# A change to a kernel

A Trainium2 kernel in raw Bass. Each change is traced through the code before it is run; then its result is given, and at the end why.

## The inputs

From the reference program:

~~~python
D_MODEL = 1024
BATCH = 1
SEQ = 2048
DEPTH = 1
DEC_BATCH = 8
DEC_SEQ = 8
PAST_LEN = 16384
PAGE_SIZE = 128
N_MEM = 256
MIX_WIDTH = 2 * D_MODEL
ML_WIDTH = D_MODEL
ML_HEADS = 4
ML_HEAD_DIM = ML_WIDTH // ML_HEADS
CONV_CH = D_MODEL // 2
CONV_K = 3
XA_WIDTH = D_MODEL // 2
XA_HEADS = 4
XA_HEAD_DIM = XA_WIDTH // XA_HEADS
CHUNK = 64
EPS = 1e-6
IN_SIZES = [ML_WIDTH] * 5 + [ML_HEADS, ML_HEADS] + [CONV_CH] * 4 + [XA_WIDTH] * 2
IN_COLS = sum(IN_SIZES)
kernel_name = "hybrid_mlstm_shortconv_memxattn_step"
_drawn_inputs = setup_inputs
def setup_inputs(seed: int = 0) -> dict:
    key = jax.random.key(seed)
    ks = jax.random.split(key, 20)
    nrm = jax.random.normal
    f32 = jnp.float32
    x_prompt = nrm(ks[0], (BATCH, SEQ, D_MODEL), f32)
    x_sample = nrm(ks[1], (DEC_BATCH, DEC_SEQ, D_MODEL), f32)
    state_mlstm_C = 0.05 * nrm(ks[2], (DEPTH, DEC_BATCH, ML_HEADS, ML_HEAD_DIM, ML_HEAD_DIM), f32)
    state_mlstm_n = 0.5 * nrm(ks[3], (DEPTH, DEC_BATCH, ML_HEADS, ML_HEAD_DIM), f32)
    state_mlstm_m = jax.random.uniform(ks[4], (DEPTH, DEC_BATCH, ML_HEADS), f32, 0.0, 4.0)
    state_conv = 0.5 * nrm(ks[5], (DEPTH, DEC_BATCH, CONV_K - 1, CONV_CH), f32)
    cache_mem_k = nrm(ks[6], (DEPTH, DEC_BATCH, N_MEM, XA_HEADS, XA_HEAD_DIM), f32)
    cache_mem_v = nrm(ks[7], (DEPTH, DEC_BATCH, N_MEM, XA_HEADS, XA_HEAD_DIM), f32)
    mem_prompt = nrm(ks[8], (BATCH, N_MEM, D_MODEL), f32)
    g_norm = 1.0 + 0.05 * nrm(ks[9], (DEPTH, D_MODEL), f32)
    w_in = nrm(ks[10], (DEPTH, D_MODEL, IN_COLS), f32) * D_MODEL ** -0.5
    forget_bias = jnp.tile(jnp.linspace(3.0, 6.0, ML_HEADS, dtype=f32), (DEPTH, 1))
    b_if = jnp.concatenate([0.1 * nrm(ks[11], (DEPTH, ML_HEADS), f32),
                            forget_bias + 0.1 * nrm(ks[12], (DEPTH, ML_HEADS), f32)], axis=-1)
    g_head = 1.0 + 0.05 * nrm(ks[13], (DEPTH, ML_WIDTH), f32)
    conv_w = nrm(ks[14], (DEPTH, CONV_K, CONV_CH), f32) * CONV_K ** -0.5
    conv_b = 0.02 * nrm(ks[15], (DEPTH, CONV_CH), f32)
    g_mem = 1.0 + 0.05 * nrm(ks[16], (DEPTH, D_MODEL), f32)
    w_mem_kv = nrm(ks[17], (DEPTH, D_MODEL, 2 * XA_WIDTH), f32) * D_MODEL ** -0.5
    w_out = nrm(ks[18], (DEPTH, MIX_WIDTH, D_MODEL), f32) * MIX_WIDTH ** -0.5
    g_final = 1.0 + 0.05 * nrm(ks[19], (D_MODEL,), f32)
    return {"x_prompt": x_prompt, "x_sample": x_sample,
            "state_mlstm_C": state_mlstm_C, "state_mlstm_n": state_mlstm_n,
            "state_mlstm_m": state_mlstm_m, "state_conv": state_conv,
            "cache_mem_k": cache_mem_k, "cache_mem_v": cache_mem_v,
            "mem_prompt": mem_prompt,
            "g_norm": g_norm, "w_in": w_in, "b_if": b_if, "g_head": g_head,
            "conv_w": conv_w, "conv_b": conv_b, "g_mem": g_mem, "w_mem_kv": w_mem_kv,
            "w_out": w_out, "g_final": g_final}
def setup_inputs(seed=0):
    import zlib
    import numpy as np
    out = dict(_drawn_inputs(seed))
    spreads = {}
    factors = {'g_head': 2.912, 'conv_b': 8.0, 'cache_mem_k': 3.737, 'cache_mem_v': 2.917}
    for name, (base, spread) in spreads.items():
        noise = np.random.default_rng([zlib.crc32(name.encode()), seed]).standard_normal(out[name].shape)
        drawn = base * np.exp(spread * noise) if base else spread * noise
        out[name] = __import__('jax').numpy.asarray(drawn.astype(out[name].dtype))
    for name, factor in factors.items():
        out[name] = (out[name] * factor).astype(out[name].dtype)
    return out
~~~

## The kernel

This version passes the check below. Parts that the changes do not touch are left out, as marked.

~~~python
from contextlib import ExitStack
import concourse.bass as bass
from concourse import mybir
F32 = mybir.dt.float32
F32R = mybir.dt.float32r
ALU = mybir.AluOpType
ACT = mybir.ActivationFunctionType
AX = mybir.AxisListType
P = 128
D = 1024
KD = D // P
T = 2048
DB, DT = 8, 8
# ... lines 14 to 41 left out
def layer(nc, x_prompt, x_sample, st_C, st_n, st_m, st_conv, mem_k, mem_v, mem_prompt,
          g_norm, w_in, b_if, g_head, conv_w, conv_b, g_mem, w_mem_kv, w_out, g_final,
# ... lines 44 to 46 left out
    with ctx:
        S, X, M = (Semaphores(nc, stage) for stage in ("proj", "attend", "recur"))
        ctx.enter_context(nc.allow_non_contiguous_dma(reason="small states and gates change their layout"))
        def dram(name, shape):
            return nc.dram_tensor(name, shape, F32, kind="Internal").ap()
        def sb(c, name, shape, dt=F32, side="left"):
            return c.enter_context(nc.sbuf_tensor(name, shape, dt, side=side))
# ... lines 54 to 61 left out
        bank = [ctx.enter_context(nc.psum_tensor(f"bank{i}", [P, 512], F32)) for i in range(8)]
        ident = sb(ctx, "ident", [P, P])
        columns = gate_columns(lambda *a: sb(ctx, *a))
        def overlay(at, name, shape, dt=F32):
            with ExitStack() as c:
                if at:
                    sb(c, "to_" + name, [P, at // 4])
                return sb(c, name, shape, dt)
        last_y = overlay(0, "last_y", [P, 2, KM, P], F32R)
        raw = sb(ctx, "raw", [P, KD, 512])
# ... lines 72 to 76 left out
        yh, yl = (overlay(137216 + 4 * D * i, name, [P, KM, P], F32R) for i, name in enumerate(("out_yh", "out_yl")))
        block = ctx.enter_context(nc.Block())
        with ExitStack() as c01:
# ... lines 80 to 82 left out
            with ExitStack() as c:
                sb(c, "xl_front", [P, 28 * HALF - (SLOTS + 2) * D])
                rows = sb(c, "rows", [P, SLOTS, D])
                gm, junk = sb(c, "gm", [P, D]), sb(c, "junk", [P, D])
            xl = sb(c01, "xl", [P, 7, 4, HALF], F32R)
            with ExitStack() as c:
                project(nc, block, S, X, lambda *a: sb(c, *a), bank, ident, w, xf, convw, wstage, xh, xl, rows, gm, junk, raw, work, yh, yl,
                        columns, x_prompt, x_sample, g_norm, mem_prompt, g_mem, w_mem_kv, mk_prompt, mv_prompt, w_in, w_out, b_if,
# ... lines 91 to 97 left out
        late_w = tuple(overlay(4 * 4 * D * i, name, [P, 4, D], F32R) for i, name in enumerate(("x_wx_h", "x_wx_l")))
        res = overlay(46080, "x_res", [P, 2, D])
        attend(nc, block, S, X, overlay, bank, w, ident, raw, work, convw, area, nT, mask, smask, kv, late_w, res, yh, yl, wmh, wml,
               work[:, 2104:2112], mem_k, mem_v, mv_prompt, w_out, x_prompt, x_sample, st_n)
        recur(nc, block, X, M, overlay, bank, w, ident, raw, last_y, work, wide, syhl, area, nT, mask, smask, columns, late_w, res, yh, yl,
# ... lines 103 to 112 left out
def row_bcast(v, n):
    return v.partition_broadcast(n)
# ... lines 115 to 124 left out
    at = a - PASS * s
# ... lines 126 to 134 left out
NR = 8
SLOTS = 7
# ... lines 137 to 147 left out
def raw_pairs(raw):
    return raw.ap().rearrange("p k n -> p (k n)").rearrange("p (r k n) -> p r k n", r=2, k=KD)
def pair_weights(w_in, kind, i):
    rows = w_in[0].rearrange("(k p) n -> p k n", p=P)
    if kind in ("u", "cv"):
        first, second = {"u": (1, 2), "cv": (0, 3)}[kind]
        return [(slice(P * j, P * (j + 1)), rows[:, :, COL_CV + a * CC + P * i:COL_CV + a * CC + P * (i + 1)])
                for j, a in enumerate((first, second))]
    at = FIRST_COLUMN[kind] + 2 * P * i
    return [(slice(0, 2 * P), rows[:, :, at:at + 2 * P])]
# ... lines 158 to 186 left out
                self.posted.append(tuple(posts))
                continue
            loads[p] += 16 * len(pair_weights_count(kind))
            self.loaded.append(loads[p])
            self.stored.append([list(x) for x in stores][p])
            for n in stored_rows(kind):
                stores[p][n] += 16 * store_parts(s, kind, i)
            self.posted.append(tuple(posts))
            if kind in ("z", "zx"):
                posts[0] += 2
            elif kind in ("u", "cv"):
                posts[0] += 1
            pairs += 1
        self.stores = stores
        self.posts = posts[0]
def pair_weights_count(kind):
    return (0, 1) if kind in ("u", "cv") else (0,)
def store_parts(s, kind, i):
    if kind == "qk":
        return 1 if i < 4 else 5
    return (4 + (s == PASSES - 1)) if kind in ("v", "o") else 1
def stored_rows(kind):
    return {"u": (), "cv": (0,), "gate": ()}.get(kind, (0, 1))
COUNTS = Counts()
def project(nc, block, S, X, sb, bank, ident, w, xf, convw, wstage, xh, xl, rows, gmem, junk, raw, work, yh, yl, columns, x_prompt, x_sample,
# ... lines 212 to 218 stand in the diff
    snap = sb("snap", [P, 4, HALF])
    stage = sb("stage", [P, 2, 2, PASS])
    xin = sb("xin2", [P, D])
    gx = sb("gx2", [P, D])
    wkv = (*(stage[:, 0].rearrange("p a n -> p (a n)")[:, 0:D], stage[:, 1].rearrange("p a n -> p (a n)")[:, 0:D]),
           snap.ap().rearrange("p a n -> p (a n)")[:, 0:D])
    memT = work[:, 0:KD * NM].rearrange("p (k s) -> p k s", k=KD)
    kvs = work[:, 0:2048].rearrange("p (i n) -> p i n", i=4)
    mkT = xin[:, :].rearrange("p (h s) -> p h s", h=H)
    ss1, sd1, rs1 = (sb(n, [P, NR]) for n in ("ss1", "sd1", "rs1"))
    eps = sb("eps", [P, 1])
    ss = sb("ss2", [P, 6, 2])
    ms = sb("ms2", [P, 6])
    rs = sb("rs2", [P, 6])
    mhalf = sb("mhalf", [P, 1])
    gall = sb("gall", [P, 15, 8])
    graw, gd = gall[:, 0:KD], gall[:, KD:12]
    gate_weights = gall.ap().rearrange("p k n -> p (k n)")
    small = sb("small", [P, 88])
    cw = small[:, 8:20].rearrange("p (a j) -> p a j", a=3)
    cb = small[:, 20:24]
    cst = small[:, 24:88].rearrange("p (b w j) -> p b w j", b=DB, w=2)
    keep = sb("keep", [P, 4, 2])
    cnew = sb("cnew", [P, 1 + DB, 2, 4])
    us = sb("us", [P, DB, 10])
    bif = sb("bif", [P, 1])
    R96 = H * NT + H * DB
    gi, gf, gF, gt, gz, gw = (sb(n, [R96, P]) for n in ("gi", "gf", "gF", "gt", "gz", "gw"))
    gi2, gf2 = gF, gw
    gm = sb("gm1", [R96, 1])
    fl, gl, mn, mprev = (sb(n, [H, NT]) for n in ("fl", "gl", "mn", "mprev"))
    ut = work[:, 0:PASS + 2]
    yc = work[:, PASS + 2:2 * PASS + 2]
# ... lines 252 to 257 stand in the diff
    G = 2 * UNITS_A_PASS + 1
    CN = COUNTS
    LAST_U = JOBS.index((PASSES - 1, "u", 3))
    mkT0, q0, yc0 = (work[:, a:b].rearrange("p (h t) -> p h t", h=4) for a, b in WORK_PARTS)
    pr0 = wstage[:, :].rearrange("p (h t) -> p h t", h=H)
    mx0, nb0, sums0, rsum0 = (work[:, 2048 + H * i:2048 + H * (i + 1)] for i in range(4))
    def row_count(u):
        return P if u < 2 else ROW_TILES[0][u - 2][1]
    def moved(u):
        return sum(1 if x < 2 else len(pieces(0, x - 2)) for x in range(u + 1))
    def backs(u, kh):
        src = bank[2 * (u % 2) + kh].ap().rearrange("p (k n) -> p k n", k=4)
        if u < 2:
            return [(memT[:, 4 * kh:4 * kh + 4, u * P:(u + 1) * P], src)]
        return [(xf[:, HOME[half, kh], :, to:to + n], src[:, :, at:at + n]) for half, to, n, at in pieces(0, u - 2)]
    def place(q):
        return q % UNITS_A_PASS
    def source(q, b):
        r = wraw[:, CN.pair[q] % 2]
        return (r[:, 0:4, 0:P], wt[:, 0], wt[:, 1], r[:, 4:8, 0:P], r[:, 0:4, P:2 * P], r[:, 4:8, P:2 * P], wt[:, 2])[b]
    def next_block(q, i):
        return {0: (2, i - 4), 1: (2, i + 3)}.get(q, (q + 1, i))
    def halves(q, b):
        return wh[:, b], wl[:, b], wl[:, b]
    def made(q, b):
        return 4 * CN.pair[q] + {1: 1, 2: 2, 4: 3, 6: 4}.get(b, 0)
# ... lines 284 to 288 left out
        s, at = q // UNITS_A_PASS, place(q) - after
# ... lines 290 to 293 left out
        to, at = {"qk": (w["qk"], 2 * i), "z": (w["z"], 2 * i),
                  "qx": (w["xa"], 2 * i), "zx": (w["xa"], 4 + 2 * i), "cv": (w["yc"], i)}[kind]
# ... lines 296 to 300 left out
        to = w["vob"][("v", "o", "qk").index(kind), PASS // SQ * s:PASS // SQ * s + groups]
        for b in range(4):
            sp.dma_start(to[:, :, 4 * f + b, :].rearrange("g i j -> i g j"),
                         made[SQ * b:SQ * (b + 1), 0:SQ * groups].rearrange("p (g j) -> p g j", j=SQ)).then_inc(sem, 16)
        if s == PASSES - 1 and kind != "qk":
            sp.dma_start(w["vo"][8 * (kind == "o") + f], made[:, SQ * groups:PASS]).then_inc(sem, 16)
    def outputs(q):
        p = CN.pair[q] % 2
        return [[stage[:, p, n, HALF * half:HALF * (half + 1)] for half in range(2)] for n in range(2)]
    def before_write(eng, q, n):
        r = CN.pair[q]
        p = r % 2
        wait(eng, S[f"stored{p}{n}"], CN.stored[q][n])
        wait(eng, S["post"], CN.posted[q - 1][0] if q else 0)
    def turned_before(s, i):
        return sum(len(pieces(x + 1, j)) for x in range(s + 1) for j in range(6) if (x, j) < (s, i))
    @block.sync
    def _(sp):
        def load_rows(u):
            wait(sp, S["x_turned"], u - SLOTS + 1)
            wait(sp, S["rows_squared"], u - SLOTS + 1)
            src = mem_prompt[0, u * P:(u + 1) * P, :] if u < 2 else x_rows(x_prompt, x_sample, 0, u - 2)
            sp.dma_start(rows[:row_count(u), u % SLOTS, :], src).then_inc(S[f"rows_loaded{u % SLOTS}"], 16)
        def load_kv(k):
            wait(sp, S["wkv_used"], k - 2)
            sp.dma_start(wkv[k % 3], w_mem_kv[0, k * P:(k + 1) * P, :]).then_inc(S[f"wkv_loaded{k % 3}"], 16)
# ... lines 327 to 341 stand in the diff
        sp.dma_start(graw[:, :, :], w_in[0, :, COL_IF:COL_IF + 8].rearrange("(k p) n -> p k n", p=P)).then_inc(S["graw_loaded"], 16)
        sp.wait_ge(S["bif_zero"], 1)
        for half in range(2):
            sp.dma_start(bif[64 * half:64 * half + 8, :], b_if[0].rearrange("(a b) -> a b", b=1)).then_inc(S["bif_loaded"], 16)
        def load(q):
            if q >= N or JOBS[q][1] == "gate":
                return
            r = CN.pair[q]
            if r >= 2:
                old = [x for x in range(q) if JOBS[x][1] != "gate" and CN.pair[x] == r - 2][0]
                sp.wait_ge(S["w_low"], CN.block[old] + 7)
            for cols, src in pair_weights(w_in, *JOBS[q][1:]):
                sp.dma_start(wraw[:, r % 2, :, cols], src).then_inc(S[f"raw_loaded{r % 2}"], 16)
        def store(q):
            if q < 0:
                return
            if JOBS[q][1] == "gate":
                s = JOBS[q][0]
                sp.wait_ge(S["gate_evacuated"], s + 1)
                for j in range(4):
                    at = PASS * s + HALF * (j // 2)
                    sp.dma_start(w["gate"][8 * (j % 2):8 * (j % 2) + 8, at:at + HALF],
                                 gst[32 * j:32 * j + 8, :]).then_inc(S["gate_out"], 16)
                return
            kind, p = JOBS[q][1], CN.pair[q] % 2
            for n in stored_rows(kind)[::-1]:
# ... lines 368 to 397 left out
        def gate_chain(q):
# ... lines 399 to 436 left out
                        gate_stores[0] += 1
                if name == "a":
                    sp.dma_start(w["wc"].rearrange("(r a) -> r a", a=1), gf[:, P - 1:P]).then_inc(S["wc_stored"], 16)
            if at == 23:
                sp.wait_ge(S["wc_stored"], 16)
                sp.dma_start(columns["wcb"][:, :], row_bcast(w["wc"][0:H * NT], P)).then_inc(S["decay_loaded"], 16)
        def conv_states(q):
            if q == G + 21:
                sp.wait_ge(S["crow_ready"], 1)
                sp.dma_start(conv_prompt[0, 0].rearrange("w (j p) -> (w j) p", p=P), crow[0:8, :]).then_inc(S["conv_state_stored"], 16)
                sp.dma_start(conv_sample[0].rearrange("b w (j p) -> (b w j) p", p=P), crow[8:72, :]).then_inc(S["conv_state_stored"], 16)
        def conv_weight(q):
            k = (q - G - 1) // 6
            if q > G and (q - G) % 6 == 1 and k < 4:
                wait(sp, S["wc_low"], k)
                sp.dma_start(wstage[:, :], w_out[0, (KM + k) * P:(KM + k + 1) * P, :]).then_inc(S["wstage_loaded"], 16)
        def next_stage(q):
            if q == N - 2:
                sp.wait_ge(S["post"], CN.posts)
                sources = (w["mkT"], w["xa"][0:H, :, 0:P].rearrange("f p t -> p f t"), w["yc"][:, :, 0:P].rearrange("f p t -> p f t"))
                for (a, b), src in zip(WORK_PARTS, sources):
                    sp.dma_start(work[:, a:b].rearrange("p (h t) -> p h t", h=4), src).then_inc(X["first_inputs"], 16)
            if q >= N - 2:
                p = CN.pair[q] % 2
                sp.wait_ge(S["w_low"], CN.block[q] + 7)
# ... lines 462 to 467 stand in the diff
        sp.dma_start(srow[24:88, :], st_conv[0].rearrange("b w (j p) -> (b w j) p", p=P)).then_inc(S["small_loaded"], 16)
        for q in range(N):
            if q + 2 < N and q:
                load(q + 2)
            load_x(q)
            next_stage(q)
            store(q - 1)
            gate_chain(q)
            conv_states(q)
            conv_weight(q)
        def finish():
            store(N - 1)
            for p in range(2):
                for n in range(2):
                    sp.wait_ge(S[f"stored{p}{n}"], CN.stores[p][n] - (16 if p == CN.pair[N - 1] % 2 else 0))
            sp.wait_ge(S["conv_state_stored"], 2 * 16)
            sp.wait_ge(S["decay_loaded"], 16)
            sp.wait_ge(S["gate_stored"], 16 * gate_stores[0])
        finish()
    @block.gpsimd
    def _(pool):
        pool.memset(eps[:, :], EPS).then_inc(S["eps_ready"], 1)
        pool.memset(ident[:, :], 0.0).then_inc(S["ident_zero"], 1)
        pool.wait_ge(S["ident_zero"], 1)
        pool.affine_select(out=ident[:, :], in_=ident[:, :], compare_op=ALU.not_equal, fill=1.0, base=0,
# ... lines 493 to 558 left out
    def _(pe):
# ... lines 560 to 568 left out
        def gates(q):
# ... lines 570 to 574 left out
            for k in range(4):
                for j, (at, x) in enumerate(((0, A11), (4, A12), (0, S1), (KD, A22))):
# ... lines 577 to 579 left out
        def turn(q):
# ... lines 581 to 586 left out
            for k in range(KD):
                m = pe.transpose(bank[6 + k // 4][:, (k % 4) * P:(k % 4) * P + n], xin[:n, k * P:(k + 1) * P], ident[:n, :n])
            m.then_inc(S["x_turned2"], 1)
        def turn_columns(q):
            if q != G + 22:
                return
            pe.wait_ge(S["gate_ws_scaled"], 1)
            pe.wait_ge(S["gate_em"], 1)
            pe.wait_ge(S["gate_scanned"], 1)
            pe.wait_ge(S["gate_evacuated"], PASSES)
            for n, tile in enumerate((gi, gw, gt)):
                m = pe.transpose(bank[6][:, n * R96:(n + 1) * R96], tile[:, :], ident[:R96, :R96])
            for j in range(4):
                for n, tile in enumerate((gi, gw, gt)):
                    m = pe.matmul(bank[7][32 * j:32 * j + DT, 8 * n:8 * n + 8], tile[:, 0:DT],
                                  ident[:R96, H * NT:R96].rearrange("p (h i j) -> p j i h", h=H, i=2)[:, j], start=True,
                                  stop=True, skip_group_check=True)
            m.then_inc(S["columns_turned"], 1)
        def turn_small(q):
            if q != 2:
                return
            pe.wait_ge(S["small_loaded"], 64)
            pe.wait_ge(S["gate_evacuated"], 1)
            pe.transpose(bank[7][:, 0:88], srow, ident[:88, :88]).then_inc(S["small_turned"], 1)
        def turn_states(q):
            if q != G + 18:
                return
            pe.wait_ge(S["post"], CN.posted[LAST_U][0] + 1)
            pe.wait_ge(S["gate_evacuated"], PASSES)
            pe.transpose(bank[7][0:72, 0:P], cnew.ap().rearrange("p s w j -> p (s w j)"), ident[:, :]).then_inc(S["states_turned"], 1)
# ... lines 617 to 622 stand in the diff
                k, st = m // 2, m % 2
                pe.wait_ge(S[f"back{k // 4}"], st + 1)
                pe.wait_ge(S[f"wkv_loaded{k % 3}"], 16 * (k // 3 + 1))
                for kv in range(2):
                    last = pe.matmul(bank[4 + 2 * st + kv][:, :], memT[:, k, st * P:(st + 1) * P],
                                     wkv[k % 3][:, kv * 512:(kv + 1) * 512], start=(k == 0), stop=(k == KD - 1))
                if st:
                    last.then_inc(S["wkv_used"], 1)
            done[0] += steps
        for u in range(NR):
            n, p = row_count(u), u % 2
            if u < 2:
                pe.wait_ge(S[f"rows_loaded{u}"], 16)
            else:
                pe.wait_ge(S["rows_normed"], u - 1)
            if u >= 2:
                pe.wait_ge(S["back0"], moved(u - 2))
                pe.wait_ge(S["back1"], moved(u - 2))
            for k in range(KD):
                m = pe.transpose(bank[2 * p + k // 4][:, (k % 4) * P:(k % 4) * P + n],
# ... lines 643 to 650 stand in the diff
            pe.wait_ge(S["out_dve"], 3 * CN.pair[N - 1])
            for h in range(H):
                m = pe.matmul(bank[h // 2][:, (h % 2) * NM:(h % 2 + 1) * NM], q0[:, h, :], mkT0[:, h, :], start=True, stop=True)
                if h % 2:
                    m.then_inc(X["scores_summed"], 1)
        def turn_mem_keys():
            pe.wait_ge(S["kv_copied"], 4)
            for st in range(2):
                for h in range(H):
                    m = pe.transpose(bank[4 + st][:, h * P:(h + 1) * P], kvs[:, 2 * st, h * P:(h + 1) * P], ident[:, :])
                m.then_inc(S["key_turned"], 1)
        for q in range(N):
            if JOBS[q][1] == "gate":
                if q == 1:
                    turn_mem_keys()
                gates(q)
                continue
            if q == 2:
                pe.wait_ge(S["mkT_ready"], 2)
            r = CN.pair[q]
            b, g, h = (bank[3 * (r % 2) + x][:, 0:HALF] for x in range(3))
            wait(pe, S["snap"], 4 * (r - 1))
            product(q, 0, b, True)
            wait(pe, S["out_dve"], 3 * (r - 2) + 2 if r >= 2 else 0)
            product(q, 1, g, True)
# ... lines 676 to 691 left out
    def _(act):
        def w_high(q, b):
# ... lines 694 to 700 left out
            act.activation(halves(q, b)[0], source(q, b), ACT.Copy).then_inc(S["w_high"], 1)
        def x_high(q, b):
            if first_of_pass(q):
# ... lines 704 to 707 left out
                act.activation(xh[:, b], xf[:, b], ACT.Copy).then_inc(S["x_high"], 1)
        def evacuate(q, i):
# ... lines 710 to 713 left out
            if i in (0, 1, 2, 4):
# ... lines 715 to 720 left out
                act.activation(snap[:, n, :], g if n == 1 else b, ACT.Copy).then_inc(S["snap"], 1)
# ... lines 722 to 730 left out
        def tanh(q, n):
# ... lines 732 to 736 left out
            dst = thc[:, :] if kind == "cv" else th[n]
            act.activation(dst, stage[:, r % 2, n, :], ACT.Tanh, scale=0.5).then_inc(S["tanh_ready"], 1)
# ... lines 739 to 755 left out
        def gate_chain(q):
# ... lines 757 to 767 left out
            if at == 24:
                act.wait_ge(S["columns_turned"], 1)
                for n, name in enumerate(("gc", "wsc", "emc")):
                    act.activation(columns[name][:, :, :], bank[6][:, n * R96:n * R96 + H * NT].rearrange("p (h c) -> p h c", h=H),
                                   ACT.Copy).then_inc(S["columns_made"], 1)
                act.wait_ge(S["gate_set"], 7)
                for j in range(4):
                    rows = slice(32 * j, 32 * j + DT)
                    act.activation(columns["sg"][rows], bank[7][rows, 0:24].rearrange("p (n i h) -> p n i h", n=3, i=2),
                                   ACT.Copy).then_inc(S["columns_made"], 1)
        def small_back(q):
            if q == 3:
                act.wait_ge(S["small_turned"], 1)
                act.activation(small[:, :], bank[7][:, 0:88], ACT.Copy).then_inc(S["small_ready"], 1)
                act.activation(work[:, 2104:2112], bank[7][:, 0:8], ACT.Copy).then_inc(S["small_ready"], 1)
            if q == G + 19:
                act.wait_ge(S["states_turned"], 1)
                act.activation(crow, bank[7][0:72, 0:P], ACT.Copy).then_inc(S["crow_ready"], 1)
        def conv_weight(q):
            at = q - G - 4
            if at >= 0 and at % 6 == 0 and at // 6 < 4:
                k = at // 6
                act.wait_ge(S["wstage_loaded"], 16 * (k + 1))
                act.activation(wch[:, k, :], wstage[:, :], ACT.Copy).then_inc(S["wc_high"], 1)
# ... lines 792 to 795 left out
            s = q // UNITS_A_PASS
            n = ROW_TILES[s + 1][i][1]
            act.wait_ge(S["pool_set"], 2)
            act.wait_ge(S["x_loaded"], 16 * (6 * s + i + 1))
            wait(act, S["x_rstd"], 6 * s + i)
            done = turned_before(s, i)
            wait(act, S["x_back0"], done)
            wait(act, S["x_back1"], done)
            for half in range(2):
                act.activation(bank[6 + half][:n, :], xin[:n, 512 * half:512 * (half + 1)], ACT.Square,
                               accum_out=ss[:n, i, half:half + 1]).then_inc(S["x_squared"], 1)
        def back(q):
            i = turned_tile(q, BACKS)
            if i is None:
                return
            s = q // UNITS_A_PASS
            act.wait_ge(S["x_turned2"], 6 * s + i + 1)
            wait(act, S["x_high"], 7 * (s + 1) if s else 0)
            wait(act, S["x_low"], 7 * (s + 1))
            src = bank[6].ap().rearrange("p (k n) -> p k n", k=4)
            for half, to, n, at in pieces(s + 1, i):
                act.activation(xf[:, HOME[half, 0], :, to:to + n], src[:, :, at:at + n], ACT.Copy).then_inc(S["x_back0"], 1)
        def square_rows(u):
            n, c = row_count(u), slice(u, u + 1)
            act.wait_ge(S[f"rows_loaded{u % SLOTS}"], 16 * (u // SLOTS + 1))
            wait(act, S["rows_squared"], u)
# ... lines 822 to 831 stand in the diff
            else:
# ... lines 833 to 847 stand in the diff
        def memory_out(q, i):
            if q == 0 and i == 3:
                act.wait_ge(S["wkv_used"], KD)
                act.wait_ge(S["rstd_ready"], 2)
                for n in range(4):
                    act.activation(kvs[:, n, :], bank[4 + n][:, :], ACT.Copy, scale=rs1[:, n // 2:n // 2 + 1]).then_inc(S["kv_copied"], 1)
            if q == 0 and i in (3, 5):
                act.wait_ge(S["kv_copied"], 4)
                for n in (i - 3, i - 2):
                    st, kv = n // 2, n % 2
                    dst = (mk_prompt, mv_prompt)[kv][0, 0].rearrange("s h d -> s (h d)")[st * P:(st + 1) * P, :]
                    act.dma_start(dst, kvs[:, n, :]).then_inc(S["kv_stored"], 16)
            if q == 1 and i == 0:
                for st in range(2):
                    act.wait_ge(S["key_turned"], st + 1)
                    act.activation(mkT[:, :, st * P:(st + 1) * P], bank[4 + st].ap().rearrange("p (h s) -> p h s", h=H),
                                   ACT.Copy).then_inc(S["mkT_ready"], 1)
                act.wait_ge(S["mkT_ready"], 2)
                act.dma_start(w["mkT"], mkT).then_inc(S["mkT_stored"], 16)
        def next_stage(q, i):
            if q != N - 1:
                return
            if i == 1:
                act.wait_ge(X["first_inputs"], 48)
                act.activation(yh[:, 0:4, :], yc0, ACT.Copy).then_inc(X["cv_high"], 1)
            if i == 4:
# ... lines 874 to 878 left out
        for q in range(N):
            for i in range(7):
# ... lines 881 to 886 left out
                if i == 3:
                    small_back(q)
                    squares(q)
                    back(q)
# ... lines 891 to 898 left out
    def _(dve):
# ... lines 900 to 913 left out
        def evacuate(q, i):
# ... lines 915 to 919 left out
            out, src, add, n = {3: (c11, h, 0, 0), 5: (c12, g, 2, 1), 6: (c21, h, 3, 0)}[i]
# ... lines 921 to 923 left out
            dve.tensor_tensor(out, src, snap[:, add, :], ALU.add).then_inc(S["out_dve"], 1)
# ... lines 925 to 983 left out
        def gate_conv(q, part):
            p = CN.pair[q] % 2
            b, z = stage[:, p, 0, :], stage[:, p, 1, :]
            if part == 0:
                tanhs[0] += 1
                dve.wait_ge(S["tanh_ready"], tanhs[0])
                ch.step(dve.scalar_tensor_tensor(z, thc[:, :], 1.0, z, ALU.add, ALU.mult))
# ... lines 991 to 1055 left out
        def norm(q):
            i = turned_tile(q, NORMS)
            if i is None:
                return
            s = q // UNITS_A_PASS
            n = ROW_TILES[s + 1][i][1]
            if s == i == 0:
                dve.wait_ge(S["gain_loaded"], 16)
            dve.wait_ge(S["x_rstd"], 6 * s + i + 1)
            dve.scalar_tensor_tensor(xin[:n, :], xin[:n, :], rs[:n, i:i + 1], gx[:n, :], ALU.mult,
                                     ALU.mult).then_inc(S["x_normed"], 1)
        def back(q):
            i = turned_tile(q, BACKS)
            if i is None:
                return
            s = q // UNITS_A_PASS
            dve.wait_ge(S["x_turned2"], 6 * s + i + 1)
            dve.wait_ge(S["gates_summed"], s + 1)
            src = bank[7].ap().rearrange("p (k n) -> p k n", k=4)
            for half, to, n, at in pieces(s + 1, i):
                dve.tensor_copy(xf[:, HOME[half, 1], :, to:to + n], src[:, :, at:at + n]).then_inc(S["x_back1"], 1)
        for tile, value in ((gi, MASKED), (gf, 0.0), (gz, 0.0), (gi2, 0.0), (gf2, 0.0)):
            dve.memset(tile[:, :], value).then_inc(S["gate_set"], 1)
        dve.memset(columns["sg"][:, 0:2], 0.0).then_inc(S["gate_set"], 1)
        dve.memset(columns["sg"][:, 2:3], 1.0).then_inc(S["gate_set"], 1)
        def norm_rows(u):
            n, c = row_count(u), slice(u, u + 1)
            dve.wait_ge(S["std_ready"], u + 1)
            dve.reciprocal(rs1[:n, c], sd1[:n, c]).then_inc(S["rstd_ready"], 1)
# ... lines 1085 to 1105 stand in the diff
        def combine_rows(b):
            at = (S1, S2, S3, S4).index(b)
            if at:
                dve.wait_ge(S["s_ready"], at)
            else:
                dve.wait_ge(S["back0"], moved(NR - 1))
# ... lines 1112 to 1119 stand in the diff
                rows_back(u - 1)
        rows_back(NR - 1)
        combine_rows(S1)
        first_low(0)
        combine_rows(S2)
        combine_rows(S3)
        combine_rows(S4)
        w_low(0, 0)
        for b in range(1, 7):
            first_low(b)
            w_low(0, b)
        dve.wait_ge(S["graw_loaded"], 16)
        dve.wait_ge(S["gall_zero"], 1)
        dve.tensor_tensor(gd[:, :, :], graw[:, 4:8, :], graw[:, 0:4, :], ALU.subtract).then_inc(S["gd_ready"], 1)
        def next_stage(q, i):
            if q != N - 1:
                return
            if i == 2:
                dve.wait_ge(X["cv_high"], 1)
                dve.tensor_tensor(yl[:, 0:4, :], yc0, yh[:, 0:4, :].bitcast(F32), ALU.subtract).then_inc(X["cv_split"], 1)
            if i == 3:
                for n in range(2):
                    dve.wait_ge(X["scores_summed"], n + 1)
                    ch.step(dve.tensor_reduce(mx0[:, 2 * n:2 * n + 2], bank[n].ap().rearrange("p (h s) -> p h s", h=2),
                                              AX.X, ALU.max))
                ch.sync()
# ... lines 1146 to 1152 left out
        for q in range(N):
            for i in range(7):
# ... lines 1155 to 1160 left out
                if i == 3:
                    back(q)
# ... lines 1163 to 1184 left out
def load_rows(sp, w, name, tile, t, sem):
    sp.dma_start(tile, w[name][:, :, t * P:(t + 1) * P].rearrange("f p t -> p f t")).then_inc(sem, 16)
def attend(nc, block, before, S, overlay, bank, w, ident, raw, work, convw, area, nT, mask, smask, kv, late_w, res, yh, yl, wmh, wml, gh,
# ... lines 1188 to 1218 left out
    at = {job: n for n, job in enumerate(jobs)}
# ... lines 1220 to 1235 left out
    def _(sp):
# ... lines 1237 to 1248 left out
        def load_x(t):
            if t < TILES:
                wait(sp, S[f"acc_stored{t % 2}"], 16 * (t // 2))
                src = tile_rows(x_rows, t) if t < NT else x_smp
                sp.dma_start(res[0:width(t), t % 2, :], src).then_inc(S[f"x_loaded{t % 2}"], 16)
# ... lines 1254 to 1306 left out
    def _(pe):
# ... lines 1308 to 1330 left out
        def turn_p(n):
            pe.wait_ge(S["p_ready"], 4 * n + 4)
            wait(pe, S["pT_ready"], 2 * n)
            for g in range(4):
                for s in range(2):
                    m = pe.transpose(bank[TURN[g // 2]][:, (g % 2) * NM + s * P:(g % 2) * NM + (s + 1) * P],
                                     pr[:, g, s * P:(s + 1) * P], ident[:, :])
# ... lines 1338 to 1359 left out
        def turn_pv(i):
# ... lines 1361 to 1363 left out
            for j in range(4):
                m = pe.transpose(bank[SPARE][:, j * P:(j + 1) * P], pvs[:, j, :], ident[:, :])
            m.then_inc(S["s_pv_turned"], 1)
        def turn_n():
            pe.wait_ge(S["s_n_loaded"], 16)
            for d in range(2):
                m = pe.transpose(bank[SPARE][:, d * DB * H:(d + 1) * DB * H], nrow[:, d * P:(d + 1) * P],
                                 ident[:DB * H, :DB * H])
# ... lines 1372 to 1429 left out
    def _(act):
        def wx_high(k):
            act.wait_ge(S[f"wx_loaded{(k - 4) // 2}"], 32)
            act.activation(wxh[k], late_weights(raw)[:, k - 4, :], ACT.Copy).then_inc(S["wx_high"], 1)
        def conv_high(t):
            if t < TILES:
                wait(act, S[f"yc_loaded{t % 2}"], 16 * ((t + 1) // 2))
                wait(act, S["cv_used"], t)
                act.activation(yh[:, 0:4, 0:width(t)], yc[t % 2][:, :, 0:width(t)], ACT.Copy).then_inc(S["cv_high"], 1)
        def xa_high(t):
# ... lines 1440 to 1444 left out
            act.activation(yh[:, 4:8, 0:width(t)], xst[:, :, :] if t < NT else sy[:, :, :], ACT.Copy).then_inc(S["xa_high"], 1)
# ... lines 1446 to 1453 left out
        def p_back(n):
            wait(act, S["pv_summed"], sum(k == "t" for k, _ in jobs[:n]))
            wait(act, S["s_pv_summed"], sum(k == "s" for k, _ in jobs[:n]))
            for i in range(2):
                act.wait_ge(S["p_turned"], 2 * n + i + 1)
                act.activation(pT[:, 2 * i:2 * i + 2, :, :],
                               bank[TURN[i]].ap().rearrange("p (h s t) -> p h s t", h=2, s=2), ACT.Copy).then_inc(S["pT_ready"], 1)
# ... lines 1461 to 1469 left out
        def wm_high(k):
            if 0 <= k < KM:
# ... lines 1472 to 1474 left out
                act.activation(wmh[:, k, :], wst[k % 2], ACT.Copy, scale=gh[:, k:k + 1]).then_inc(S["wm_high"], 1)
# ... lines 1476 to 1486 left out
        for t in range(TILES):
# ... lines 1488 to 1496 left out
            for n in todo:
# ... lines 1498 to 1500 left out
                else:
# ... lines 1502 to 1504 left out
                    act.activation(pvs.rearrange("p j e -> p (j e)"), bank[PV][:, :], ACT.Copy).then_inc(S["s_pv_copied"], 1)
            if t == 0:
                load_keys(0)
                act.wait_ge(S["s_n_turned"], 1)
                act.activation(nT[:, :, :], bank[SPARE][:, 0:2 * DB * H].rearrange("p (d r) -> p d r", d=2),
                               ACT.Copy).then_inc(S["s_n_copied"], 1)
    @block.vector
    def _(dve):
# ... lines 1513 to 1533 left out
        def xa_low(t):
            dve.wait_ge(S["xa_high"], t + 1)
            src = xst[:, :, :] if t < NT else sy[:, :, :]
            dve.tensor_tensor(low(t, 4), src, yh[:, 4:8, 0:width(t)].bitcast(F32),
# ... lines 1538 to 1622 left out
def recur(nc, block, before, S, overlay, bank, w, ident, raw, last_y, work, wide, syhl, area, nT, mask, smask, columns, late_w, res, yh, yl,
# ... lines 1624 to 1714 left out
    def _(sp):
# ... lines 1716 to 1738 left out
        def gates(t):
            if 0 < t < NT:
                sp.wait_ge(S["y_split"], 2 * t)
                load_rows(sp, w, "z", z, t, S["z_loaded"])
# ... lines 1743 to 1761 left out
        load_rows(sp, w, "z", z, 0, S["z_loaded"])
# ... lines 1763 to 1781 left out
        sp.dma_start(gf[:, :], row_bcast(g_final, P)).then_inc(S["gf_loaded"], 16)
# ... lines 1783 to 1817 left out
    def _(pool):
        def ahead(t):
# ... lines 1820 to 1828 left out
            pool.tensor_tensor(nm[:, :, :], br[p][:, 0, :, :], mask[:, :].unsqueeze(1).broadcast_to([P, H, P]),
                               ALU.add).then_inc(S["nm_ready"], 1)
            for h in range(H if t else 0):
                wait(pool, S["num_summed"], 4 * (t - 1) + h + 1 if t >= 2 else 0)
                pool.tensor_tensor(qs[:, 2 * h:2 * h + 2, :], qk[:, p, 2 * h:2 * h + 2, :],
                                   br[p][:, 1, h, :].unsqueeze(1).broadcast_to([P, 2, P]),
                                   ALU.mult).then_inc(S["qs_ready"], 1)
        def ahead_unit(u):
# ... lines 1837 to 1841 left out
            pool.tensor_tensor(sqs[:, :, :], sq[:, p, :, :], sbr[:, p, 1, :].unsqueeze(1).broadcast_to([P, 2, SG]),
                               ALU.mult).then_inc(S["s_qs_ready"], 1)
        steps = [0]
        def power(ready, value, ss, ms, out, scale, done):
# ... lines 1846 to 1849 left out
            n = out.shape[1]
# ... lines 1851 to 1879 left out
    def _(pe):
        def turn_keys(t):
# ... lines 1882 to 1889 left out
            for i in range(8):
                m = pe.transpose(bank[1 + i // 4][:, (i % 4) * P:(i % 4 + 1) * P], qk[:, p, 8 + i, :], ident[:, :])
# ... lines 1892 to 1991 left out
        def unit_turn_vo(u):
# ... lines 1993 to 1995 left out
            for a in range(4):
                m = pe.transpose(bank[3][:, a * P:(a + 1) * P], svo[a], ident[:, :])
            m.then_inc(S["s_vo_turned"], 1)
        def turn_y(t):
# ... lines 2000 to 2003 left out
            for i in range(8):
                m = pe.transpose(bank[3 + i // 4][:, (i % 4) * P:(i % 4 + 1) * P],
                                 th[t % 2][:, i * P:(i + 1) * P], ident[:, :])
                if i % 4 == 3:
                    m.then_inc(S["y_turned"], 1)
        def turn_n():
            pe.wait_ge(S["C_updated"], updates_before(NT))
            pe.wait_ge(S["s_y_out"], 2 * UNITS)
            for d in range(2):
                m = pe.transpose(bank[SPARE][:DB * H, d * P:(d + 1) * P], nT[:, d, :], ident[:, :])
            m.then_inc(S["s_n_back"], 1)
        def unit_front(t, u):
# ... lines 2016 to 2019 left out
            for d in range(2):
                pe.transpose(bank[SPARE][:, d * P:(d + 1) * P], skp[:, p, d, :], ident[:, :])
# ... lines 2022 to 2041 left out
        def unit_turn_y(t, u):
            pe.wait_ge(S["s_y_ready"], u + 1)
            wait(pe, S["C_updated"], updates_before(t + 1))
            for d in range(2):
                m = pe.transpose(bank[SPARE][:, d * P:(d + 1) * P], so[:, u % 2, d * P:(d + 1) * P], ident[:, :])
# ... lines 2047 to 2100 left out
    def _(act):
# ... lines 2102 to 2107 left out
        def keys(t):
            if t >= NT:
                return
            if t >= SQUARES_FROM:
                act.wait_ge(S["keys_turned"], t - SQUARES_FROM + 1)
                for h in range(H):
                    act.activation(kw[t % 2][:, h, :], kw[t % 2][:, h, :], ACT.Copy, scale=wsc[:, h, t:t + 1]).then_inc(S["kw_ready"], 1)
# ... lines 2115 to 2117 left out
            for h in range(H):
                act.wait_ge(S["k_turned"], 2 * t + h // 2 + 1)
                act.activation(kw[t % 2][:, h, :], bank[1 + h // 2][:, (h % 2) * HD:(h % 2 + 1) * HD], ACT.Copy,
# ... lines 2121 to 2139 left out
        def unit_vo_back(u):
# ... lines 2141 to 2145 left out
            act.activation(sv[:, p, 0:HD], bank[3][:, 0:HD], ACT.Copy).then_inc(S["s_v_ready"], 1)
            act.activation(so[:, p, :], bank[3][:, HD:2 * HD], ACT.Tanh, scale=0.5).then_inc(S["s_vo_ready"], 1)
        def y_high(t):
# ... lines 2149 to 2155 left out
            for i in range(2):
                act.wait_ge(S["y_gated"], 2 * t + i + 1)
                act.activation(split_y(t)[0][:, 4 * i:4 * i + 4, :], z[:, 4 * i:4 * i + 4, :], ACT.Copy).then_inc(S["y_high"], 1)
# ... lines 2159 to 2161 left out
        def unit_front(u):
# ... lines 2163 to 2169 left out
            act.activation(skw[:, :, :], bank[SPARE][:, 0:2 * P].rearrange("p (d x) -> p d x", d=2), ACT.Copy,
# ... lines 2171 to 2204 left out
        act.activation(syh, sy, ACT.Copy).then_inc(S["s_y_high"], 1)
        act.wait_ge(S["s_n_back"], 1)
        act.activation(nrow[:, :], bank[SPARE][:DB * H, 0:HD], ACT.Copy).then_inc(S["s_n_out"], 1)
# ... lines 2208 to 2227 left out
    def _(dve):
# ... lines 2229 to 2333 left out
        def update(t, j):
            dve.wait_ge(S["dC_summed"], updates_before(t) + j + 1)
            if j == 8:
                (i, h), p = unit(back_of(t)), back_of(t) % 2
                n = sC[p][:, :, :, HD]
                ch.step(dve.tensor_tensor(n, n, swcb[:, h, 4 * i:4 * i + 4].unsqueeze(2).broadcast_to([P, 4, 2]), ALU.mult))
# ... lines 2340 to 2452 left out
        dve.tensor_tensor(fold, ident[:, 0:TS], ident[:, TS:P], ALU.add).then_inc(S["fold_set"], 1)
# ... lines 2454 to 2469 left out
_INS = ["x_prompt", "x_sample", "state_mlstm_C", "state_mlstm_n", "state_mlstm_m", "state_conv", "cache_mem_k",
        "cache_mem_v", "mem_prompt", "g_norm", "w_in", "b_if", "g_head", "conv_w", "conv_b", "g_mem", "w_mem_kv",
# ... lines 2472 to 2474 left out
def kernel(**inputs):
# ... lines 2476 to 2480 left out
    args = [nc.dram_tensor(n, a.shape, F32, kind="ExternalInput").ap() for n, a in arrays.items()]
    args += [nc.dram_tensor(f"out_{i}", s, F32, kind="ExternalOutput").ap() for i, s in enumerate(_OUTS)]
# ... lines 2483 to 2485 left out
~~~

## The check

Each version is built for the chip and then run in the instruction-level simulator with its race detector on. The run must end, and the outputs must be finite and agree with the reference within bounds. A version can fail by a data race, a semaphore race, a deadlock, NaN or inf, wrong values, a read of memory that it has not written, or a refusal by the build. The simulator fills memory that was never written with NaN and refuses most reads of bytes that still belong to an earlier tile.

## Change 1, to the kernel above

~~~diff
--- before.py
+++ after.py
@@ -212,7 +212,7 @@
             g_norm, mem_prompt, g_mem, w_mem_kv, mk_prompt, mv_prompt, w_in, w_out, b_if,
             g_head, conv_w, conv_b, st_conv, st_m, conv_prompt, conv_sample, m_prompt, m_sample):
     wch, wcl = convw[:, 0], convw[:, 1]
-    gcol = gmem[:, 0:KD]
+    gcol = gmem[:, 0:2 * KD]
     wraw = raw_pairs(raw)
     wt = sb("wt", [P, 3, 4, P])
     wh, wl = sb("wh", [P, 7, 4, P], F32R), sb("wl", [P, 7, 4, P], F32R)
@@ -252,6 +252,7 @@
     th = (work[:, 0:PASS], work[:, PASS + 2:2 * PASS + 2])
     thc = sb("thc", [P, PASS])
     crow = thc[0:72, 0:P]
+    grow = thc[0:2 * KD, 0:P]
     srow = gt[0:88, :]
     gst = work[:, 0:HALF]
     N = len(JOBS)
@@ -327,15 +328,12 @@
         load_rows(0)
         load_rows(1)
         load_kv(0)
+        load_kv(1)
         load_rows(2)
-        sp.dma_start(gx[:, :], row_bcast(g_norm[0], P)).then_inc(S["gain_loaded"], 16)
         load_rows(3)
-        load_rows(4)
-        load_kv(1)
-        load_rows(5)
-        load_rows(6)
         load_kv(2)
-        load_rows(7)
+        for u in range(4, NR):
+            load_rows(u)
         sp.dma_start(wraw[:, 0, :, :], pair_weights(w_in, *PAIRS[0])[0][1]).then_inc(S["raw_loaded0"], 16)
         for k in range(3, KD):
             load_kv(k)
@@ -462,6 +460,7 @@
                 for k in (2 * p, 2 * p + 1):
                     sp.dma_start(late_weights(raw)[:, k, :], w_out[0, (12 + k) * P:(13 + k) * P, :]).then_inc(X[f"wx_loaded{p}"], 16)
         load(2)
+        sp.dma_start(gx[:, :], row_bcast(g_norm[0], P)).then_inc(S["gain_loaded"], 16)
         sp.dma_start(srow[0:8, :], g_head[0].rearrange("(f p) -> f p", p=P)).then_inc(S["small_loaded"], 16)
         sp.dma_start(srow[8:20, :], conv_w[0].rearrange("a (j p) -> (a j) p", p=P)).then_inc(S["small_loaded"], 16)
         sp.dma_start(srow[20:24, :], conv_b[0].rearrange("(j p) -> j p", p=P)).then_inc(S["small_loaded"], 16)
@@ -617,6 +616,8 @@
         pe.wait_ge(S["ident_ready"], 1)
         for k in range(WARM):
             pe.transpose(bank[7][:, 0:P], ident[:, :], ident[:, :])
+        pe.wait_ge(S["gains_loaded"], 32)
+        pe.transpose(bank[7][:, 0:2 * KD], grow, ident[:2 * KD, :2 * KD]).then_inc(S["gains_turned"], 1)
         done = [0]
         def key_values(steps):
             for m in range(done[0], done[0] + steps):
@@ -643,8 +644,8 @@
                                  rows[:n, u % SLOTS, k * P:(k + 1) * P], ident[:n, :n])
             m.then_inc(S["x_turned"], 1)
             if u:
-                key_values(2 if u == 1 else 1)
-        key_values(2 * KD - NR)
+                key_values(3 if u == 1 else 1)
+        key_values(2 * KD - NR - 1)
         def first_scores():
             pe.wait_ge(X["first_inputs"], 48)
             pe.wait_ge(S["snap"], 4 * CN.pair[N - 1])
@@ -822,10 +823,6 @@
             act.activation(junk[:n, :], rows[:n, u % SLOTS, :], ACT.Square, accum_out=ss1[:n, c]).then_inc(S["rows_squared"], 1)
             act.wait_ge(S["rows_squared"], u + 1)
             act.activation(sd1[:n, c], ss1[:n, c], ACT.Sqrt, scale=1.0 / D, bias=eps[:n, :]).then_inc(S["std_ready"], 1)
-        def rows_back(u):
-            act.wait_ge(S["x_turned"], u + 1)
-            for dst, src in backs(u, 0):
-                act.activation(dst, src, ACT.Copy).then_inc(S["back0"], 1)
         def first_high(b):
             if b in (S1, S2, S3, S4):
                 act.wait_ge(S["s_ready"], {S1: 1, S2: 2, S3: 3, S4: 4}[b])
@@ -833,15 +830,13 @@
                 act.wait_ge(S["back0"], moved(NR - 1))
                 act.wait_ge(S["back1"], moved(NR - 1))
             act.activation(xh[:, b], xf[:, b], ACT.Copy).then_inc(S["x_high"], 1)
-        act.dma_start(gcol, g_mem[0].rearrange("(k p) -> p k", p=P)).then_inc(S["gm_loaded"], 16)
+        for n, g in enumerate((g_mem, g_norm)):
+            act.dma_start(grow[KD * n:KD * (n + 1), :], g[0].rearrange("(k p) -> k p", p=P)).then_inc(S["gains_loaded"], 16)
         act.wait_ge(S["eps_ready"], 1)
         act.activation(sd1[:, 0:1], eps[:, :], ACT.Sqrt).then_inc(S["sqrt_table"], 1)
         act.wait_ge(S["sqrt_table"], 1)
         for u in range(NR):
             square_rows(u)
-            if u > 2:
-                rows_back(u - 1)
-        rows_back(NR - 1)
         for b in range(7):
             first_high(b)
             w_high(0, b)
@@ -1085,21 +1080,15 @@
             if u < 2:
                 return
             dve.wait_ge(S["rstd_ready"], u + 1)
-            if u == 2:
-                dve.wait_ge(S["gain_loaded"], 16)
-            dve.scalar_tensor_tensor(rows[:n, u % SLOTS, :], rows[:n, u % SLOTS, :], rs1[:n, c], gx[:n, :],
-                                     ALU.mult, ALU.mult).then_inc(S["rows_normed"], 1)
-        def memory_back(u):
-            dve.wait_ge(S["x_turned"], u + 1)
-            dve.wait_ge(S["gm_loaded"], 16)
-            for kh in range(2):
-                (dst, src), = backs(u, kh)
-                dve.tensor_tensor(dst, src, gcol[:, 4 * kh:4 * kh + 4].unsqueeze(2).broadcast_to([P, 4, P]),
-                                  ALU.mult).then_inc(S[f"back{kh}"], 1)
+            dve.tensor_scalar(rows[:n, u % SLOTS, :], rows[:n, u % SLOTS, :], rs1[:n, c], None,
+                              ALU.mult).then_inc(S["rows_normed"], 1)
         def rows_back(u):
             dve.wait_ge(S["x_turned"], u + 1)
-            for dst, src in backs(u, 1):
-                dve.tensor_copy(dst, src).then_inc(S["back1"], 1)
+            for kh in range(2):
+                at = 4 * kh + KD * (u >= 2)
+                for dst, src in backs(u, kh):
+                    dve.tensor_tensor(dst, src, gcol[:, at:at + 4].unsqueeze(2).broadcast_to(src.shape),
+                                      ALU.mult).then_inc(S[f"back{kh}"], 1)
         def first_low(b):
             dve.wait_ge(S["x_high"], b + 1)
             dve.tensor_tensor(xl[:, b], xf[:, b], xh[:, b].bitcast(F32), ALU.subtract).then_inc(S["x_low"], 1)
@@ -1112,8 +1101,11 @@
                 dve.wait_ge(S["back1"], moved(NR - 1))
             first, second, op = ((S3, A22, ALU.add), (S1, A11, ALU.subtract), (A11, S3, ALU.subtract), (A12, S2, ALU.subtract))[at]
             dve.tensor_tensor(xf[:, b], xf[:, first], xf[:, second], op).then_inc(S["s_ready"], 1)
+        dve.wait_ge(S["gains_turned"], 1)
+        dve.tensor_copy(gcol, bank[7][:, 0:2 * KD]).then_inc(S["gains_ready"], 1)
+        dve.wait_ge(S["gains_ready"], 1)
         for u in range(2):
-            memory_back(u)
+            rows_back(u)
         for u in range(NR):
             norm_rows(u)
             if u > 2:
~~~

### Trace

1. The hunks in order.
 - `gcol` widens from `gmem[:, 0:8]` to `gmem[:, 0:16]`.
 - New `grow = thc[0:16, 0:P]`.
 - SP load order changes: kv 1 goes before rows 2, kv 2 goes after rows 3, and rows 4 to 7 follow. The `gx` load leaves this place.
 - The `gx` load is reissued after `load(2)`.
 - PE gains a wait `gains_loaded` >= 32 and a transpose of `grow` into bank 7, columns 0:16, incrementing `gains_turned`.
 - `key_values` becomes 3 at u=1 and `2 * KD - NR - 1` at the end.
 - ACT loses `rows_back`. Its `gcol` DMA becomes two DMAs into `grow`.
 - DVE `norm_rows` multiplies by `rs1` only. `memory_back` goes, and `rows_back` covers both halves and all units with a gain multiply.
 - DVE gains a copy of bank 7 into `gcol`, plus `gains_ready`.

2. Do the gains arrive in the right columns? The source `g[0].rearrange("(k p) -> k p", p=P)` gives row k, element p = g[128k+p]. `g_mem` fills rows 0:8 and `g_norm` fills rows 8:16. The transpose with `ident[:16, :16]` gives [128, 16], where column k at partition p is g[128k+p]. `backs(u, kh)` holds k blocks 4kh to 4kh+3. `at = 4 * kh + KD * (u >= 2)` gives 0 and 4 for u<2 and 8 and 12 for u>=2. u<2 is the memory and the rest is x. The columns match.

3. Is `grow` written before it is read? Each of the two DMAs adds 16 and PE waits for 32, the full total, so an early partial count cannot pass it. The Trainium skill's page on DMA says only the full count means that the data landed, and 32 is that count for both together. `thc` has its own allocation. Its printed later writers are the ACT tanh and `crow`. ACT reaches them after `first_high` waits on `back0`, which follows DVE's `gains_turned` wait, so the PE read is finished. This closes.

4. Bank 7: who else touches columns 0:16? The warm transposes come first on PE, and the Trainium skill's TensorE page says that MATMULs complete in program order. DVE waits `gains_turned` >= 1 and then copies. PE's next bank 7 write is `key_values` with st=1, kv=1, i.e. m=1, at u=1, after `pe.wait_ge(S["back0"], 2)`. DVE issues its second `back0` increment only after `dve.wait_ge(S["gains_ready"], 1)`, so the read is over. Meanwhile PE writes banks 0 to 3. There is no collision.

5. Is `gcol` visible to the DVE multiply? `gains_ready` is incremented by the copy and waited on by DVE itself before `rows_back(0)`. The same-engine hazard is fenced.

6. Does the `gcol` area overlap something now live longer? `xl_front`, `rows`, `gm` and `junk` sum to 28*HALF floats, which is exactly `xl`. So `gcol` lies under `xl`. `gcol` is now read until `rows_back(7)`. The first `xl` writes are `first_low`, first called after `combine_rows(S1)`, which waits `back0` and `back1` >= `moved(NR - 1)`. Every multiply has completed by then. The last `rows` reads by PE are covered by `x_turned` >= 8 in `rows_back(7)`. The `junk` writes are covered by `std_ready` >= 8. This closes.

7. Counts of `back0` and `back1`. Each unit increments each by its number of pieces, 1 for u<2, as `moved` says. u=0 gives 1 and 1, u=1 gives 2 and 2, and later units add `len(pieces(0, u-2))`. All increments now come from DVE in order, which is stricter than two engines. PE at u=2 waits `moved(0)` = 1 on both before reusing banks 0 and 1. At u=7 it waits `moved(5)` before reusing banks 2 and 3. DVE has read a piece when it increments.

8. `key_values` total: 3 + 6*1 + (16-8-1) = 16 = 2*KD. This agrees. By hand:
 - u=1 runs m=0, 1, 2, i.e. k=0 st 0 and 1, then k=1 st 0. It needs `wkv_loaded1` >= 16, and `load_kv(1)` is issued with no effective wait.
 - u=2 runs m=3.
 - u=3 runs m=4, k=2, whose load follows rows 3.
 - u=5 runs m=6, k=3.
 - u=7 runs m=8, k=4. The tail runs m=9 to 15.

9. Can the SP order deadlock? `load_rows(4..6)` have thresholds <= 0. `load_rows(7)` waits `x_turned` >= 1 and `rows_squared` >= 1. `x_turned` 1 needs rows 0 and the gains DMAs, which ACT issues before any wait of its own in this sequence. `load_kv(3)` waits `wkv_used` >= 1, raised at m=1 in u=1, which needs `back0` = 2 from DVE and so only x_turned 2. `load_kv(4)` waits 2, raised at m=3 in u=2. PE at u=2 needs `rows_normed` >= 1, hence ACT's `std_ready` 3 and rows 2, already issued. `load_kv(5)` waits 3, raised at m=5 in u=4. For k=7 the wait is 5, raised at m=9 in the tail. There is no cycle.

10. DVE sequence: `rows_back(0)` and `rows_back(1)` need PE units 0 and 1. PE unit 1 waits only `rows_loaded1`, and its `key_values(3)` comes after its `x_turned`. Then norms 0, 1, 2, 3 and `rows_back(2)`. PE unit 2 needs norm 2 and `moved(0)`. At the end come norm 7, `rows_back(6)` and `rows_back(7)`. Norm 7 needs `std_ready` 8, hence row 7 in slot 0, gated by x_turned 1. ACT's `square_rows` loop has no wait on DVE. No cycle here.

11. Slot 0 reuse: PE's u=0 wait and ACT's u=0 wait on `rows_loaded0` are both past before SP starts the second load, because `x_turned` 1 and `rows_squared` 1 gate it. No other increment can meet those waits.

12. Removed waits: `gain_loaded` at u==2 went with the `gx` read. Is `gx` still guarded in the later `norm`? It has `if s == i == 0: dve.wait_ge(S["gain_loaded"], 16)` ahead of its first read. The moved load sits after `load(2)`; with q=1 the gate job, q=2 is pair 1, so r < 2 and there is no wait. `gm_loaded` loses its producer and its printed consumer together.

13. ACT without `rows_back`: do the xf readers stay ordered? `first_high` waits `back0` and `back1` to `moved(NR - 1)`, or `s_ready`, which DVE raises after the same waits. PE's products of job 0 write banks 0 to 2 and consume xh, whose production follows those waits, so DVE's bank reads are over. `memT` is written by DVE and read by PE after `back`. ACT overwrites it as `kvs` after `wkv_used` >= 8.

14. Legality. The multiply has one PSUM input and one SBUF input with a step-0 last dimension and writes float32; the page on PSUM allows one PSUM tensor input on VectorE. `dst` and `src` are both [P, 4, n], and the gain broadcasts to `src.shape`. `tensor_scalar` takes a [n, 1] float32 pointer scalar and one op, ordinary for VectorE. The transpose has 16 input partitions and a 16x16 identity. The DMA to partitions 8:16 is allowed.

15. Values: before, (x*rs)*g and then an exact transpose. Now x*rs, the transpose, then *g. Memory rows keep g only and take `rs1` in ACT's `kvs` copy. The result is the same to rounding.

16. The `Semaphores` class lines are left out. The change adds three names and drops one, and nothing printed shows a limit reached.

17. Weighing: no fault was found. The riskiest new access is the DVE read of bank 7 beside PE's `key_values` writes. It is closed by `pe.wait_ge(S[f"back{k // 4}"], st + 1)`, reached only after `gains_ready`. Next is the longer life of `gcol` under `xl`, closed by the `moved(NR - 1)` waits in `combine_rows`. The forecast is that the version passes.

Verdict before the run: it passes the check (chance of passing: 88 in 100).

### Result

The version passed the check. It also gave the right result on a Trainium2 chip.

## Why change 1 passed

A near version deadlocked:

~~~text
DeadlockException: Deadlock detected!
simulate(): machine quiescent with 22 timeline(s) still parked — deadlock:
  Core 0: DVE is stuck at I-16206 (EventSemaphore, just before kernel.py:1059): gain_loaded_proj (Sem207) is 0 and must be >= 16. Nothing found on this core adds to it.
  Core 0: ACT is stuck at I-12498 (EventSemaphore, just before kernel.py:721): product_proj (Sem174) is 35 and must be >= 36. P
~~~

From that version to this one:

~~~diff
--- before.py
+++ after.py
@@ -461,4 +461,5 @@
                     sp.dma_start(late_weights(raw)[:, k, :], w_out[0, (12 + k) * P:(13 + k) * P, :]).then_inc(X[f"wx_loaded{p}"], 16)
         load(2)
+        sp.dma_start(gx[:, :], row_bcast(g_norm[0], P)).then_inc(S["gain_loaded"], 16)
         sp.dma_start(srow[0:8, :], g_head[0].rearrange("(f p) -> f p", p=P)).then_inc(S["small_loaded"], 16)
         sp.dma_start(srow[8:20, :], conv_w[0].rearrange("a (j p) -> (a j) p", p=P)).then_inc(S["small_loaded"], 16)
~~~

The easiest break is the moved `gx` load. The change removes its early issue and its early consumer in `norm_rows`, but the later `norm(q)` still reads `gx[:n, :]` behind `if s == i == 0: dve.wait_ge(S["gain_loaded"], 16)`. The reissued line after `load(2)`, `sp.dma_start(gx[:, :], row_bcast(g_norm[0], P)).then_inc(S["gain_loaded"], 16)`, supplies that count.

The near version differs by that line alone. Its message has DVE at I-16206 with `gain_loaded_proj` at 0, needing 16, and "Nothing found on this core adds to it". ACT waiting at `product_proj` 35 for 36 is likely downstream of the stalled norm.

The deciding rule comes from the code and the message: a surviving wait needs a surviving increment.

The new gain path holds too. PE waits for `gains_loaded` 32, both DMAs in full, as the Trainium skill's DMA page requires. DVE fences its copy with `gains_ready` before reading `gcol`. PE rewrites bank 7 only at m=1, after `back0` reaches 2, which DVE posts later than that copy. `gcol` lies under `xl`, and `combine_rows(S1)` waits for `moved(NR - 1)` on both counters before any `first_low` write.

The trace in hindsight. The forecast was right. Step 12 decided it: it asked whether the remaining `norm` still had its `gain_loaded` guard and found the load reissued after `load(2)`, the line whose absence hung the near version. Step 17 nevertheless ranked the bank 7 read as riskiest and did not name the `gx` load.

Recounted: `key_values` runs 3 + 6 + 7 = 16 = 2 * KD, and the three early buffers with `xl_front` sum to 28 * HALF.

Step 16 rested on the left-out `Semaphores` class, and step 12's claim that `load(2)` has no wait rested partly on the left-out job list. The pass shows that neither was a fault for this build. The chip run gave the right result as well.

To carry over. When a load is moved because its first consumer was rewritten, list every remaining wait on its semaphore and every remaining read of its buffer, and confirm that one issue of the load still feeds them without depending on them.
